# A change to a kernel

A Trainium2 kernel in raw Bass. Each change is traced through the code before it is run; then its result is given, and at the end why.

## The inputs

From the reference program:

~~~python
D_MODEL = 1024
BATCH = 1
SEQ = 512
DEPTH = 1
CHUNK = 64
N_LEFT_CHUNKS = 8
BAND = (N_LEFT_CHUNKS + 1) * CHUNK
ATT_HEADS = 8
ATT_HEAD_DIM = 64
D_ATT = ATT_HEADS * ATT_HEAD_DIM
D_CONV = D_MODEL // 2
CONV_WIDTH = 3
MAX_REL = 128
N_REL = 2 * MAX_REL + 1
EPS = 1e-6
NEG_BIG = -1e30
IN_SIZES = (D_ATT, D_ATT, D_ATT, D_ATT, D_CONV, D_CONV, D_CONV, D_CONV, D_MODEL, D_MODEL)
IN_COLS = sum(IN_SIZES)
IN_SPLITS = tuple(int(s) for s in np.cumsum(IN_SIZES)[:-1])
DEPTH_2 = 2
HEAD_DIM = 128
N_HEADS_A = 4
A_WIDTH = N_HEADS_A * HEAD_DIM
IDX_HEADS = 8
IDX_DIM = 64
IDX_TOPK_MAX = 256
N_HEADS_B = 4
GLA_DK = 64
GLA_DV = 128
GLA_GATE_RANK = 16
GLA_TAU = 16.0
B_WIDTH = N_HEADS_B * GLA_DV
N_HEADS_C = 8
C_WIDTH = N_HEADS_C * HEAD_DIM
SB_QBLOCK = 128
ROPE_THETA = 500000.0
ROPE_FRACTION = 4
D_FF = 4 * D_MODEL
N_EVEN = (DEPTH_2 + 1) // 2
N_ODD = DEPTH_2 // 2
AB_PROJ = sum(AB_SIZES)
_drawn_inputs = setup_inputs
def setup_inputs(seed=0):
    out = dict(first_inputs(seed))
    for name, value in second_inputs(seed + 1).items():
        if name != "x":
            out[name + "_2"] = value
    return out
def setup_inputs(seed=0):
    import zlib
    import numpy as np
    out = dict(_drawn_inputs(seed))
    spreads = {}
    factors = {'rel_bias': 4.642,
     'conv_b': 4.54,
     'gq_a_2': 8.0,
     'gk_a_2': 8.0,
     'b_gate_2': 2.978,
     'g_gla_2': 6.639,
     'gq_c_2': 8.0,
     'gk_c_2': 8.0}
    for name, (base, spread) in spreads.items():
        noise = np.random.default_rng([zlib.crc32(name.encode()), seed]).standard_normal(out[name].shape)
        drawn = base * np.exp(spread * noise) if base else spread * noise
        out[name] = __import__('jax').numpy.asarray(drawn.astype(out[name].dtype))
    for name, factor in factors.items():
        out[name] = (out[name] * factor).astype(out[name].dtype)
    return out
~~~

## The kernel

This version passes the check below. Parts that the changes do not touch are left out, as marked.

~~~python
from contextlib import ExitStack
import numpy as np
import concourse.bass as bass
from concourse import mybir
P = 128
S = 512
D = 1024
KC = D // P
NT = S // P
TW = 256
CH = 64
NCH = S // CH
# ... lines 13 to 51 left out
class Part:
# ... lines 53 to 56 left out
    def __init__(self, f, p):
        self.f, self.p, self.g = f, p, 4 * f + p
        self.first, self.last = p == 0, p == 3
        self.halves = 2 * PRODUCTS * self.g
        self.adds = (4 * ADDS + 2) * f + ADDS * p
    def buffer(self, role):
        if role in self.BEFORE:
            return self.buffer(self.BEFORE[role])
        return self.START[role] if self.first else Part(self.f, self.p - 1).buffer(self.PART_BEFORE[role])
# ... lines 66 to 101 left out
        self.eng, self.sem, self.done, self.k, self.i, self.per = eng, sem, 0, 0, None, 0
# ... lines 103 to 107 left out
    def step(self, ins):
        ins.then_inc(self.sem, 1)
        if self.i is None:
            self.done += 1
            self.eng.wait_ge(self.sem, self.done)
        else:
            self.k += 1
            self.eng.wait_ge(self.sem, self.i * self.per + (self.done + self.k))
def build(nc, xT, wst, upq_d, quart_d, par_d, wg_d, rb_d, small_d, mask_d, tab_d, tok_d, gain_d, twice_d, out):
    with ExitStack() as ctx:
# ... lines 118 to 122 left out
        def sem(name):
            return ctx.enter_context(nc.semaphore(name))
# ... lines 125 to 135 left out
        wide = sb("wide", [P, 16, S])
# ... lines 137 to 149 left out
        cols = sb("cols", [P, 56])
        iw = sb("iw", [P, NT, 8])
        top8 = sb("top8", [P, 3, 8])
        ps = {b: ctx.enter_context(nc.psum_tensor(f"ps_{b}", [P, S], F))
              for b in ("G0", "G1", "C0", "C1", "C2", "AV", "ST", "SX")}
        ident = small[:, C_ID:C_ID + P]
        bias = tabs[:].rearrange("p a n -> p (a n)").rearrange("p (h n) -> p h n", h=8)
        nmax, ssum, rsum, eps_c, one_r = cols[:, 0:4], cols[:, 4:8], cols[:, 8:12], cols[:, 12:13], cols[:, 13:14]
        gq_scaled = cols[:, 14:15]
        rt = cols[:, 24:28]
        TOKEN_ROOT, token_r2, minus_r2 = (cols[:, 16:20], cols[:, 20:24], cols[:, 28:32]), cols[:, 44:48], cols[:, 48:52]
        gain2 = sb("gain2", [P, KC])
        acc = [fb[:, n, :] for n in range(2)]
        ROOT = (tmp[:, 5, :], tmp[:, 6, :], tmp[:, 7, :])
        LAST_ROOT = (wide[:, 14, :], wide[:, 15, :], PTB[:, S:2 * S])
        sq_parts = [(oh[:, 6 + n, :], ol[:, 6 + n, :]) for n in range(2)]
        far_eps = wide[:, 7, :]
        final_y = SbB[:, 832:1088], PTB[:, 1024:1280]
        z_tanh = (tmp[:, 2, :], tmp[:, 3, :], tmp[:, 4, :], tmp[:, 6, :])
        tokn = sb("tokn", [P, 48])
        eps4, gain_qk = tokn[:, 0:4], tokn[:, 4:6]
        TOK = [tuple(tokn[:, 8 + 20 * n + 4 * j:12 + 20 * n + 4 * j] for j in range(5)) for n in range(2)]
        turn_c, turn_s = SbB[:, 0:256], SbB[:, 256:512]
        tok_tab, tok_gain = SbB[:, 512:768], SbB[:, 768:832]
        bfar = cols[:, 16:24]
        twice, twice_swapped = Sb[64:128, 512:640], Sb[64:128, 640:768]
        two_masks = small[:, C_SN:C_SN + P].rearrange("p (a n) -> p a n", a=1).to_broadcast([P, 2, P])
        def diagonals(x):
            return (x[:, 0:2 * S].rearrange("p (a n) -> p a n", a=2)[:, :, 0:P],
                    x[:, 1280 - S:1280].rearrange("p (a n) -> p a n", a=2)[:, :, P:2 * P])
        loaded, par_in = sem("loaded"), sem("par_in")
        h_in = [sem(f"h_in{k}") for k in range(KC)]
        raw_full = [sem(f"raw_full{s}") for s in range(2)]
        raw_half = [sem(f"raw_half{s}") for s in range(2)]
        weight_in = [sem(f"weight_in{c}") for c in range(KC)]
        x_half, first_hi, first_lo, z_set = (sem(n) for n in ("x_half", "first_hi", "first_lo", "z_set"))
        part_hi, part_lo, part_used = sem("part_hi"), sem("part_lo"), sem("part_used")
        third_tile_hi, third_tile_lo = sem("third_tile_hi"), sem("third_tile_lo")
        w_hi, w_lo = sem("w_hi"), sem("w_lo")
        done = {b: sem(f"done_{b}") for b in ps}
        moved = {b: sem(f"moved_{b}") for b in ps}
        consts_set, dve_set = sem("consts_set"), sem("dve_set")
        pool_step = sem("pool_step")
        dve_step, act_step = sem("dve_step"), sem("act_step")
        tanh_set, v_set = sem("tanh_set"), sem("v_set")
        s_max, s_exp, s_rec, p_ready = sem("s_max"), sem("s_exp"), sem("s_rec"), sem("p_ready")
        cat_lo, y_lo = sem("cat_lo"), sem("y_lo")
        hid_set, value_sums = sem("hid_set"), sem("value_sums")
        buffer_in, weight_sums = [sem(f"buffer_in{b}") for b in range(6)], sem("weight_sums")
        s2_first, s2_second, s4_in, t2_in, t4_in = (sem(n) for n in ("s2_first", "s2_second", "s4_in", "t2_in", "t4_in"))
        n_set, x_hi, x_lo, op_hi, op_lo = (sem(n) for n in ("n_set", "x_hi", "x_lo", "op_hi", "op_lo"))
        x_t2, x_sums = sem("x_t2"), sem("x_sums")
        kept, joined = sem("kept"), sem("joined")
        half_hi, half_lo, half_done = sem("half_hi"), sem("half_lo"), sem("half_done")
        row_hi, row_lo, second_pair_hi, second_pair_lo = (sem(n) for n in (
            "row_hi", "row_lo", "second_pair_hi", "second_pair_lo"))
        s1_hi, s1_lo, s4_hi, s4_lo = (sem(n) for n in ("s1_hi", "s1_lo", "s4_hi", "s4_lo"))
        second_hi, next_hi, acc_added = sem("second_hi"), sem("next_hi"), sem("acc_added")
        y_turned, h_new, h_turned, acc_from_h = (sem(n) for n in ("y_turned", "h_new", "h_turned", "acc_from_h"))
        h_final = sem("h_final")
        tok_in, turn_set, twice_in = sem("tok_in"), sem("turn_set"), sem("twice_in")
        q_sq, q_ms, q_y0, q_y, q_norm, q_rot, q_turn = (sem(n) for n in (
            "q_sq", "q_ms", "q_y0", "q_y", "q_norm", "q_rot", "q_turn"))
        third_hi, third_lo = sem("third_hi"), sem("third_lo")
        sq_whole, sq_low = sem("sq_whole"), sem("sq_low")
        sq_ready, sq_added, sq_used, acc_set = (sem(n) for n in ("sq_ready", "sq_added", "sq_used", "acc_set"))
        masks_set, rt_set = sem("masks_set"), sem("rt_set")
        r_set, carried = sem("r_set"), sem("carried")
        st_x, st_y, st_applied = sem("st_x"), sem("st_y"), sem("st_applied")
        n_f, n_hi, n_lo = sem("n_f"), sem("n_hi"), sem("n_lo")
        tables_in = sem("tables_in")
        rope_x, rope_c, rope_out, x_set = sem("rope_x"), sem("rope_c"), sem("rope_out"), sem("x_set")
        idx_acc = sem("idx_acc")
        g_log, g_scan, g_exp, g_prod, g_silu = (sem(n) for n in ("g_log", "g_scan", "g_exp", "g_prod", "g_silu"))
        sp_log, a_ready, diag_set, last_diag_set = (sem(n) for n in ("sp_log", "a_ready", "diag_set", "last_diag_set"))
        ob_lo = sem("ob_lo")
        o_set, o_hi = sem("o_set"), sem("o_hi")
        stored = sem("stored")
        def passed(eng, sem_, n):
            eng.wait_ge(sem_, n + 1)
        use, count = {}, {}
        def book(bank, key):
            use[key] = (bank, count.get(bank, 0))
            count[bank] = count.get(bank, 0) + 1
        MIX = (("C0", "C1", "C2"), ("ST", "SX", "AV"))
        MIX_Sb, MIX_PT = (Sb, SbB), (PT, PTB)
        def side(hd):
            return 1 if hd in (11, 19) else 0
        def book_scores(hd):
            for b, bank in enumerate(MIX[side(hd)]):
                book(bank, ("score", hd, b))
        def book_turns(hd):
            for b, bank in enumerate(MIX[side(hd)]):
                book(bank, ("turn", hd, b))
        MIX_MAX, MIX_SUM, MIX_REC = (nmax, cols[:, 32:36]), (ssum, cols[:, 36:40]), (rsum, cols[:, 40:44])
# ... lines 245 to 330 left out
        GAIN = [par[:, b:b + KC] for b in (G_NORM, G_FINAL)] + [gain2] + [par[:, b:b + KC] for b in (G_FFN0, G_MIX1, G_FFN1)]
# ... lines 332 to 348 left out
        x_t1_sum = s1
# ... lines 350 to 360 left out
        XT1, XT4, X22 = ((in_h[:, 0, :, :], in_h[:, 1, :, :]), (in_h[:, 2, :, :], in_h[:, 3, :, :]),
                         (in_tmp[:, 0, :, :], in_tmp[:, 1, :, :]))
        def quadrant(row, tokens, n=None):
            x = slice(TW, S) if tokens == 0 else slice(0, TW)
            lo = 1 - row
            if n is None:
                return wide[:, lo:8:2, x]
            return wide[:, 4 * n + lo:4 * n + lo + 3:2, x]
# ... lines 369 to 504 left out
        def _(pe):
# ... lines 506 to 519 left out
            def three(o, ah, al, bh, bl, first, last):
                mm(o, ah, bh, start=first, stop=False)
# ... lines 522 to 533 left out
            def project_some(st, k, xh, xl, chunks, first, last):
                o = take_block(st, k) if first else ps[f"G{st.bank(k)}"]
                s, col = st.slot(k // 2), k % 2 * P
                for c in chunks:
                    ins = three(o[:], wh[s][:, c, col:col + P], wl[s][:, c, col:col + P], xh[:, c, :], xl[:, c, :],
                                first and c == chunks[0], last and c == chunks[-1])
# ... lines 540 to 1127 left out
            def layer(f):
                for p in range(4):
                    pt = Part(f, p)
                    g = pt.g
                    def x_first(c):
                        if pt.first:
                            pe.wait_ge(x_lo, 8 * f + c + 1)
                    def x_second(c):
                        if pt.first:
                            pe.wait_ge(x_lo, 8 * f + 4 + c + 1)
                    def turns_first(c):
                        if pt.first and c >= 2:
                            turn_h(f, 2 + c)
                    def turns_second(c):
                        if pt.first and c < 2:
                            turn_h(f, 6 + c)
                    def token_sums(c):
                        if pt.first and c == 2:
                            pe.wait_ge(acc_from_h, 8 * f + 7)
                            token_stat((3, 5)[f])
                    def operand(n):
                        if pt.first:
                            pe.wait_ge(op_lo, 4 * f + n)
                    if pt.first:
# ... lines 1152 to 1158 left out
                    if not pt.first:
# ... lines 1160 to 1164 left out
                    operand(1)
                    up_product(pt, 2, UX, False, XT2, between=token_sums)
                    if pt.first:
# ... lines 1168 to 1170 left out
                    operand(2)
                    up_product(pt, 3, UY, True, XT3)
                    pe.wait_ge(kept, 8 * g + 4)
                    operand(3)
                    up_product(pt, 4, UX, False, XT1)
                    pe.wait_ge(kept, 8 * g + 6)
                    operand(4)
                    up_product(pt, 5, UY, False, XT4)
                    pe.wait_ge(joined, 6 * g + 4)
# ... lines 1180 to 1188 left out
                    pe.wait_ge(joined, 6 * g + 6)
                    product(pt, 0, X, True, first_row)
                    if pt.first:
                        pe.wait_ge(st_applied, STAT[("norm", (3, 5)[f])] + 1)
                    product(pt, 1, V, pt.first, second_row)
# ... lines 1194 to 1240 left out
        def _(act):
            A = nc.scalar.activation
            chain = Tally(act, act_step)
# ... lines 1244 to 1252 left out
            def copy_out(dst, st, k, scale=1.0, src=lambda o: o[:], bank=None):
                o = ready_block(st, k)
                o = o if bank is None else ps[bank]
                A(dst, src(o), ACT.Copy, scale=scale).then_inc(moved[f"G{st.bank(k)}"], 1)
            def square(key, src):
# ... lines 1258 to 1261 left out
                A(sq_parts[key[1] % 2][0] if high else sq[:, q % 2, :], src, ACT.Square).then_inc(sq_ready, 1)
            def rsqrt(key, root=ROOT):
                y, y2, ms = root
                act.wait_ge(st_x, STAT[key] + 1)
                chain.step(A(y, ms, ACT.Ln))
                chain.step(A(y, y, ACT.Exp, scale=-0.5))
                A(y2, y, ACT.Square).then_inc(st_y, 1)
# ... lines 1269 to 1272 left out
            def feed(n, c, odd):
                if not isinstance(c, int):
                    act.sem_inc(carried, 1)
                A(chunk(mh, c), chunk(h, c), ACT.Copy, scale=col_at(GAIN[n], c)).then_inc(n_hi, 1)
                for a in range(2 if n == 2 else 1):
# ... lines 1278 to 1281 left out
                    A(sq[:, (SQ[("norm", n)] + b) % 2, :], chunk(h, c), ACT.Square,
                      scale=col_at(GAIN[1], c) if a else 1.0).then_inc(sq_ready, 1)
            def feed_up(f, c, odd):
                n, i = (3, 5)[f], c % 4
                x = slice(0, TW) if c >= 4 else slice(TW, S)
                A(wide[:, 2 * i:2 * i + 2, x], h[:, c, :].rearrange("p (a n) -> p a n", a=2), ACT.Copy,
                  scale=GAIN[n][:, c:c + 1]).then_inc(n_set, 1)
                if c >= 4:
                    A(X22[0][:, i, :], h[:, c, 0:TW], ACT.Copy, scale=GAIN[n][:, c:c + 1])
                A((X21 if c >= 4 else X11)[0][:, i, :], h[:, c, TW:S], ACT.Copy, scale=GAIN[n][:, c:c + 1]).then_inc(
                    x_hi, 1)
                act.wait_ge(sq_added, c + (ADD_OF[n] - 1))
                A(sq[:, (SQ[("norm", n)] + odd) % 2, :], h[:, c, :], ACT.Square).then_inc(sq_ready, 1)
            def weight_half(pt, k, a):
# ... lines 1296 to 1304 left out
                if k > 1 or not pt.first:
                    act.wait_ge(half_done, pt.half(k - 2, a))
                A(flat(wh[pt.slot(k)])[:, x], weights_of(pt, role)[:, x], ACT.Copy).then_inc(half_hi, 1)
            def exp_scores(hh, at):
                a = side(hh)
                for t in range(NT):
                    act.wait_ge(s_max, at(t))
# ... lines 1312 to 1321 left out
            def first_square(c):
                A(wide[:, c, :], h[:, c, :], ACT.Square).then_inc(sq_ready, 1)
# ... lines 1324 to 1326 left out
            for c in range(KC):
# ... lines 1328 to 1330 left out
                if c == 0:
                    act.wait_ge(par_in, 16)
                    act.wait_ge(x_half, 16)
                    A(mh[:, 0, 0:TW], h[:, 0, 0:TW], ACT.Copy, scale=GAIN[0][:, 0:1]).then_inc(first_hi, 1)
                act.wait_ge(h_in[c], 16)
                A(mh[:, c, half:S], h[:, c, half:S], ACT.Copy, scale=GAIN[0][:, c:c + 1]).then_inc(n_hi, 1)
# ... lines 1337 to 1350 left out
            def tanh_half(dst, st, k):
                return A(dst, ready_block(st, k)[:], ACT.Tanh, scale=0.5)
# ... lines 1353 to 1356 left out
            def token_values(t, o):
                return A(wide[:, 8:16:2, t * P:(t + 1) * P], o[:].rearrange("p (j n) -> p j n", j=4), ACT.Copy,
                         scale=rt[:, t:t + 1])
# ... lines 1360 to 1373 left out
            for k in range(4):
# ... lines 1375 to 1378 left out
                A(z_tanh[k], wide[:, 2 * k + 9, :], ACT.Tanh, scale=0.5).then_inc(tanh_set, 1)
# ... lines 1380 to 1456 left out
            def values_out(dst, st, k, half):
                o = ready_block(st, k)
                for a in range(2):
                    t = 2 * half + a
                    last = A(dst[:, a * TW:(a + 1) * TW], o[:, a * TW:(a + 1) * TW], ACT.Copy, scale=rt[:, t:t + 1])
                last.then_inc(moved[f"G{st.bank(k)}"], 1)
            def index_relu(n):
# ... lines 1464 to 1468 left out
                A(sq[:, n % 2, 0:w], bank_of(("idx", n))[:, 0:w], ACT.Relu, scale=0.125).then_inc(
# ... lines 1470 to 1472 left out
            for p in range(2):
# ... lines 1474 to 1480 left out
                chain.step(A(tmp[:, 3, :], tmp[:, 2, :], ACT.Abs))
                chain.step(A(tmp[:, 3, :], tmp[:, 3, :], ACT.Exp, scale=-1.0))
                A(tmp[:, 3, :], tmp[:, 3, :], ACT.Ln, bias=1.0).then_inc(g_log, 1)
                for k in range(6):
# ... lines 1485 to 1489 left out
                    if k == 1:
                        act.wait_ge(g_scan, 3 * p + 1)
                        A(eb, tmp[:, 3, :], ACT.Exp, scale=1 / 16).then_inc(g_exp, 1)
                        act.wait_ge(g_scan, 3 * p + 2)
                        A(qm, tmp[:, 2, :], ACT.Exp, scale=1 / 16).then_inc(g_exp, 1)
                        A(km, tmp[:, 2, :], ACT.Exp, scale=-1 / 16).then_inc(g_exp, 1)
                        act.wait_ge(g_scan, 3 * p + 3)
                        A(kd, kd, ACT.Exp, scale=1 / 16).then_inc(g_exp, 1)
# ... lines 1498 to 1502 left out
                    elif k == 4:
# ... lines 1504 to 1512 left out
                        A(tmp[:, 5, :], Sb[:, 512:1024], ACT.Tanh, scale=0.5).then_inc(g_silu, 1)
# ... lines 1514 to 1523 left out
                A(PTB[:, 0:S], tmp[:, 4, :], ACT.Tanh, scale=0.5).then_inc(g_silu, 1)
# ... lines 1525 to 1527 left out
            def attention_group(name, g, hd, prev, qk0, soft):
# ... lines 1529 to 1541 left out
                def softplus(hh, banks):
# ... lines 1543 to 1547 left out
                    chain.step(last)
                    chain.step(A(x, x, ACT.Exp, scale=-1.0))
# ... lines 1550 to 1559 left out
                def raw_block(k):
# ... lines 1561 to 1568 left out
                    for r in range(4):
                        x = slice(r * P, (r + 1) * P)
                        ins = A(whole[:, x], tmp[:, k, x], ACT.Square, accum_out=ss[:, r:r + 1])
                    ins.then_inc(q_sq, 1)
                def root_block(k):
# ... lines 1574 to 1576 left out
                    chain.step(A(y0, ms, ACT.Ln))
                    chain.step(A(y0, y0, ACT.Exp, scale=-0.5))
                    A(y2, y0, ACT.Square).then_inc(q_y0, 1)
                def scale_block(k):
# ... lines 1581 to 1583 left out
                    for r in range(4):
                        x = tmp[:, k, r * P:(r + 1) * P]
                        ins = A(x, x, ACT.Copy, scale=y[:, r:r + 1])
                    ins.then_inc(q_norm, 1)
                def upright_out(hh):
                    for a, key in enumerate((("qT", hh), ("kT", hh))):
                        ready(act, key)
                        release(A(wide[:, 8 + 2 * (hh % 2) + a, :], bank_of(key)[:], ACT.Copy, scale=gain_qk[:, a:a + 1]), key)
# ... lines 1592 to 1673 left out
                    split(st, 0)
                else:
                    split(st, 0)
                    weights(prev)
                    evac_qk(0, 0)
                    exponential(prev)
                evac_qk(1, 1)
                rsqrt(("qk", qk0))
                if prev is not None:
                    turn(prev)
                split(st, 1)
                evac_qk(2, 2)
                rsqrt(("qk", qk0 + 1))
                if prev is not None:
                    weights(prev + 1)
                evac_qk(3, 3)
                split(st, 2)
                if prev is not None:
                    exponential(prev + 1)
                values_out(wide[:, (3 if g % 2 else 12), :], st, 4, 0)
                rsqrt(("qk", qk0 + 2))
                if prev is not None:
                    turn(prev + 1)
                values_out(wide[:, (4 if g % 2 else 13), :], st, 5, 1)
                if not soft and g == 3:
                    act.wait_ge(raw_full[s], so_.tile_use(1) * 16 + 16)
                    passed(act, done["G1"], so_.block_use(0))
                    A(wh[s][:, :KC // 2, :], raw[s][:, :KC // 2, :], ACT.Copy).then_inc(third_hi, 1)
                rsqrt(("qk", qk0 + 3))
            for g in range(2):
                attention_group("dsa", g, 8 + 2 * g, 6 + 2 * g if g else None, 0, True)
            attention_group("dsa", 2, None, 10, 0, True)
            out_projection("outab", 3)
            def layer(f):
                for p in range(4):
                    pt = Part(f, p)
                    g = pt.g
                    def hi(k, a):
                        weight_half(pt, k, a)
                    def from_h(i):
                        act.wait_ge(h_turned, 8 * f + i + 1)
                        A(accumulator(i % 4, i // 4), ps[BANK_H[i % 4]][:], ACT.Copy).then_inc(acc_from_h, 1)
                    def keep(k, banks, row, tokens):
                        act.wait_ge(half_done, pt.half(k, 1))
                        for n in range(2):
                            A(quadrant(row, tokens, n), ps[banks[n]][:].rearrange("p (c n) -> p c n", c=2),
                              ACT.Copy).then_inc(kept, 1)
                    def squared(row, tokens, at, scale):
                        act.wait_ge(joined, 6 * g + at)
                        q = quadrant(row, tokens)
                        chain.step(A(q, q, ACT.Relu, scale=scale))
                        A(q, q, ACT.Square).then_inc(hid_set, 1)
                    def operand(x, src, sem_, n, scale=1.0):
                        act.wait_ge(sem_, n)
                        A(x[0], src, ACT.Copy, scale=scale).then_inc(op_hi, 1)
                    if pt.first:
                        passed(act, done["G1"], END_BLOCKS[f] // 2)
                    hi(1, 0)
                    hi(1, 1)
                    if pt.first:
# ... lines 1734 to 1739 stand in the diff
                    if pt.first:
                        from_h(6)
                        act.wait_ge(x_sums, 12 * f + 4)
                    keep(0, UX, 0, 0)
                    hi(2, 1)
                    if pt.first:
                        from_h(7)
# ... lines 1747 to 1754 stand in the diff
                        act.wait_ge(op_lo, 4 * f + 2)
                    keep(2, UX, 1, 0)
                    hi(4, 1)
                    if pt.first:
                        operand(XT4, quadrant(0, 1), x_sums, 12 * f + 12)
                    hi(5, 0)
                    keep(3, UY, 1, 1)
                    hi(5, 1)
                    if pt.first:
                        rsqrt(("norm", (3, 5)[f]), TOKEN_ROOT)
                    hi(6, 0)
                    hi(6, 1)
                    squared(1, 1, 4, -1.0)
                    act.wait_ge(hid_set, 5 * g + 2)
                    A(ring_hi[:, 0, :, :], quadrant(1, 1), ACT.Copy).then_inc(row_hi, 1)
                    hi(7, 0)
                    hi(7, 1)
                    squared(1, 0, 6, -1.0)
                    hi(8, 0)
                    act.wait_ge(half_done, pt.half(6, 1))
                    if pt.first:
                        act.wait_ge(op_lo, 4 * f + 4)
                    for n in range(2):
                        A(quadrant(0, 1, n), ps[UX[n]][:].rearrange("p (c n) -> p c n", c=2), ACT.Relu).then_inc(kept, 1)
                    for n in range(2):
                        q = quadrant(0, 1, n)
                        act.wait_ge(kept, 8 * g + 7 + n)
                        A(q, q, ACT.Square).then_inc(hid_set, 1)
                        act.wait_ge(hid_set, 5 * g + 4 + n)
                        A(ring_hi[:, 1, 2 * n:2 * n + 2, :], q, ACT.Copy).then_inc(row_hi, 1)
                    hi(8, 1)
                    hi(9, 0)
                    hi(9, 1)
                    for c in range(4):
                        act.wait_ge(value_sums, 16 * g + 3 * c + 3)
                        A(ring_hi[:, 2:4, c, :], wide[:, 2 * c, :].rearrange("p (s n) -> p s n", s=2), ACT.Copy,
                          scale=-1.0).then_inc(second_pair_hi, 1)
                    hi(10, 0)
                    hi(10, 1)
                    A(ring_hi[:, 0, :, :], s1, ACT.Copy).then_inc(s1_hi, 1)
                    hi(11, 0)
                    hi(11, 1)
                    for a in range(2):
                        act.wait_ge(value_sums, 16 * g + 12 + 2 * a + 2)
                        A(ring_hi[:, 1:3, 2 * a:2 * a + 2, :].rearrange("p s c n -> p c s n"),
                          wide[:, 4 * a + 1:4 * a + 4:2, :].rearrange("p c (s n) -> p c s n", s=2), ACT.Copy).then_inc(s4_hi, 1)
                    hi(12, 0)
                    hi(12, 1)
                    hi(13, 0)
                    hi(13, 1)
                    if not pt.last:
                        for a in range(2):
                            weight_half(Part(f, p + 1), 0, a)
                if f:
                    return
                st = Step("stick", 0)
                def stick_half(k, a, sem_):
                    s, x = st.slot(k), slice(4 * a, 4 * a + 4)
                    act.wait_ge(raw_full[s], st.tile_use(k) * 16 + 16)
                    act.wait_ge(half_done, pt.half(12 + k, a))
                    A(wh[s][:, x, :], raw[s][:, x, :], ACT.Copy).then_inc(sem_, 1)
                stick_half(0, 0, next_hi)
                stick_half(0, 1, w_hi)
                act.wait_ge(sq_used, STAT[("norm", 4)])
                for c in range(KC):
                    act.wait_ge(h_new, c + 1)
                    feed(4, c, c % 2)
                    if c == 1:
                        stick_half(1, 0, second_hi)
                    if c == 2:
                        stick_half(1, 1, w_hi)
            layer(0)
            for g in range(4):
                attention_group("stick", g, 12 + 2 * g, 10 + 2 * g if g else None, 8 + 4 * g, False)
            attention_group("stick", 4, None, 18, 0, False)
            out_projection("outc", 5)
            layer(1)
        @block.gpsimd
        def _(pool):
# ... lines 1834 to 1942 left out
            def enter(f):
# ... lines 1944 to 1946 left out
                def difference(c):
                    pool.wait_ge(n_set, 8 * f + c + 1)
                    g.tensor_tensor(x_t1_sum[:, c, :], wide[:, 2 * c + 1, TW:S], wide[:, 2 * c, TW:S], ALU.subtract).then_inc(
                        x_sums, 1)
# ... lines 1951 to 1954 left out
                    add_squares(n, c, c % 2)
                    if c < 4:
                        difference(c)
                    if c == 0:
                        weight_in(pt, "a11", "s1")
                    if c < 2:
                        weight_sum(s3, a11, s1_, range(4 * c, 4 * c + 4))
                    if c == 2:
                        weight_in(pt, "a22")
                        pool.wait_ge(weight_sums, 8 * pt.g + 2)
                    if c in (2, 3):
                        weight_sum(s1_, s1_, a22, range(4 * c - 8, 4 * c - 4))
                    if c == 5:
                        second_sum(pt)
                for c in range(4):
                    pool.wait_ge(n_set, 8 * f + 5 + c)
                    b12 = wide[:, 2 * c, TW:S]
                    g.tensor_tensor(b12, wide[:, 2 * c, 0:TW], b12, ALU.subtract).then_inc(x_sums, 1)
                pool.wait_ge(x_t2, f + 1)
                for c in range(4):
                    b21 = wide[:, 2 * c + 1, 0:TW]
                    g.tensor_tensor(b21, x_t2_sum[:, c, :], b21, ALU.subtract).then_inc(x_sums, 1)
            enter(0)
            def layer(f):
                for p in range(4):
                    pt = Part(f, p)
                    n, sums = pt.g + 1, 16 * pt.g
                    s2, s4 = weights_of(pt, "s2"), weights_of(pt, "a12")
                    t1_, t3, b22, b11 = (weights_of(pt, r) for r in ("t1", "t3", "b22", "b11"))
                    t2, t4 = weights_of(pt, "t2"), weights_of(pt, "b21")
                    def value_sum(k, dst, x, y, op):
                        g.tensor_tensor(dst, x, y, op).then_inc(value_sums, 1)
                    def halves(c):
                        return (wide[:, 2 * c, 0:TW], wide[:, 2 * c, TW:S],
                                wide[:, 2 * c + 1, 0:TW], wide[:, 2 * c + 1, TW:S])
                    pool.wait_ge(half_lo, pt.half(1, 1))
                    pool.wait_ge(s2_first, 16 * n)
                    pool.wait_ge(s2_second, 16 * n)
                    g.dma_start(s4, s2, accum_op=ALU.add).then_inc(s4_in, 16)
                    weight_in(pt, "t1", "b22")
                    pool.wait_ge(half_lo, pt.half(4, 1))
                    weight_sum(t3, b22, t1_)
                    weight_in(pt, "t2")
                    pool.wait_ge(weight_sums, 8 * n - 2)
                    g.dma_start(t2, t3, accum_op=ALU.add).then_inc(t2_in, 16)
                    weight_in(pt, "b11")
                    weight_sum(t1_, t1_, b11)
                    pool.wait_ge(hid_set, 5 * pt.g + 3)
                    pool.wait_ge(row_lo, 3 * pt.g + 1)
                    if pt.g:
                        pool.wait_ge(s1_lo, pt.g)
                    if pt.first:
                        pool.wait_ge(op_lo, 4 * f + 3)
                    for c in range(4):
                        a11, a21, _, a22 = halves(c)
                        value_sum(3 * c, s1[:, c, :], a22, a21, ALU.subtract)
                        value_sum(3 * c + 1, a21, a21, a11, ALU.subtract)
                        pool.wait_ge(value_sums, sums + 3 * c + 2)
                        value_sum(3 * c + 2, a11, a11, s1[:, c, :], ALU.add)
                    pool.wait_ge(half_lo, pt.half(8, 1))
                    pool.wait_ge(t2_in, 16 * n)
                    g.dma_start(t4, t2, accum_op=ALU.add).then_inc(t4_in, 16)
                    pool.wait_ge(value_sums, sums + 12)
                    for c in range(4):
                        a11, _, a12, _ = halves(c)
                        pool.wait_ge(row_lo, 3 * pt.g + c // 2 + 2)
                        value_sum(12 + c, a12, a11, a12, ALU.subtract)
                    if not pt.last:
                        nx = Part(f, p + 1)
                        weight_in(nx, "a11", "s1")
                        pool.wait_ge(half_lo, pt.half(11, 1))
                        weight_sum(weights_of(nx, "s3"), weights_of(nx, "a11"), weights_of(nx, "s1"))
                        second_sum(nx)
                        weight_in(nx, "a22")
                        weight_sum(weights_of(nx, "s1"), weights_of(nx, "s1"), weights_of(nx, "a22"))
                if not f:
                    clear(4)
                    for c in range(KC):
                        add_squares(4, c, c % 2)
            layer(0)
            def only_earlier(hh):
                for n, x in enumerate(diagonals(MIX_PT[side(hh)])):
                    settled(pool, ("turn", hh, n + 1))
                    g.tensor_tensor(x, x, two_masks, ALU.mult).then_inc(diag_set, 1)
            for n in range(16):
                st, q = Step("stick", n // 4), SQ[("qk", 8 + n)]
                whole, (hi, lo) = sq[:, q % 2, :], sq_parts[n % 2]
                stands(pool, st, n % 4)
                g.tensor_tensor(whole, tmp[:, n % 2, :], tmp[:, n % 2, :], ALU.mult).then_inc(sq_whole, 1)
                pool.wait_ge(sq_whole, n + 1)
                pool.wait_ge(sq_ready, q + 1)
                if n >= 2:
                    pool.wait_ge(sq_used, STAT[("qk", 8 + n)] - 1)
                g.tensor_tensor(lo, whole, hi.bitcast(F), ALU.subtract).then_inc(sq_low, 1)
                if n > 4 and n % 2:
# ... lines 2050 to 2063 left out
        def _(dve):
            v = nc.vector
            chain = Tally(dve, dve_step)
            step = chain.step
# ... lines 2068 to 2121 left out
            def reciprocals(a, at):
                dve.wait_ge(s_exp, at)
# ... lines 2124 to 2201 left out
            with dve.Fori(0, 4) as i:
                st = Step("mix1", i)
                chain.loop(i, 8)
# ... lines 2205 to 2260 left out
            chain.end(4)
            with dve.Fori(0, 2) as i:
                st = Step("join1", i)
                chain.loop(i, 8)
                for t in range(2):
                    for c in range(2):
                        k = 4 * t + 2 * c
                        n = 2 * t + c
                        def at(x, base):
# ... lines 2270 to 2272 left out
                        stt(out=fb[:, 0, :], in0=at(wide, 8), scalar=1.0, in1=ready_block(st, k),
                            op0=ALU.add, op1=ALU.mult).then_inc(moved[f"G{st.bank(k)}"], 1)
                        moved_block(stt(out=fb[:, 1, :], in0=at(wide, 0), scalar=1.0, in1=ready_block(st, k + 1),
# ... lines 2276 to 2280 left out
                        step(ts(at(nh, 0), fb[:, 0, :], 0.5, None, ALU.mult))
                        stt(out=at(nl, 0), in0=fb[:, 0, :], scalar=0.5, in1=at(nh, 0).bitcast(F), op0=ALU.mult,
                            op1=ALU.subtract).then_inc(y_lo, 1)
                        dve.wait_ge(y_lo, i * 4 + (n + 1))
            chain.end(2)
# ... lines 2286 to 2343 left out
            def final_normed(first, end):
                for c in range(first, end):
# ... lines 2346 to 2353 left out
            def token_scales(at):
                v.tensor_reduce(rt, tmp[:, 4, :].rearrange("p (t n) -> p t n", t=NT), AX, ALU.add).then_inc(rt_set, 1)
                dve.wait_ge(rt_set, at)
# ... lines 2357 to 2671 left out
                    choose(0, 1, 1)
                    sums(3)
                    choose(0, 0, 1)
                    roots(2)
                    roots(3)
                    if g:
                        final_normed(4, 6)
                    choose(0, 0, 1)
                    rotated(2)
                    rotated(3)
                    choose(0, 1, 1)
                    if g == 0:
                        assert taken[1:] == [TOPK // 8] * 3
                        step(ts(idx[:, P:1280], idx[:, P:1280], -3.2e38, NEG, ALU.is_gt, ALU.mult))
                    if prev is not None:
                        output(prev + 1)
                        final_normed(6, KC)
                    return
                apply(0)
                split(st, 1)
                apply(1)
                output(prev)
                weights(prev + 1)
                split(st, 2)
                apply(2)
                apply(3, lambda: output(prev + 1))
            for g in range(2):
                attention_group("dsa", g, 8 + 2 * g, 6 + 2 * g if g else None, 0, True)
            attention_group("dsa", 2, None, 10, 0, True)
            residual("outab", 3)
            def layer(f):
                def final_h(c):
                    dve.wait_ge(y_turned, c + 1)
                    v.tensor_copy(h[:, c, :], ps[BACK[c]][:]).then_inc(h_new, 1)
                    dve.wait_ge(h_new, c + 1)
                def subtract(hi, lo, x):
                    return tt(lo, x, hi.bitcast(F), ALU.subtract)
                for p in range(4):
                    pt = Part(f, p)
                    g = pt.g
                    def lo(k, a):
                        weight_half(pt, k, a)
                    def join(k, at, banks, row, tokens):
                        dve.wait_ge(kept, 8 * g + at)
                        dve.wait_ge(half_done, pt.half(k, 1))
                        for n in range(2):
                            q = quadrant(row, tokens, n)
                            tt(q, q, ps[banks[n]][:].rearrange("p (c n) -> p c n", c=2), ALU.add).then_inc(joined, 1)
                    def add_up(part, i, banks, t, n, scale=token_r2):
                        count = part.added(i) - 2
                        dve.wait_ge(half_done, part.half(DOWN + i, 1))
                        for b in range(2):
                            dve.wait_ge(half_done, part.half(DOWN + i, 1))
                            to = accumulator(2 * t + b, n)
                            stt(out=to, in0=ps[banks[b]][:], scalar=scale[:, 2 * t + b:2 * t + b + 1], in1=to,
                                op0=ALU.mult, op1=ALU.add).then_inc(acc_added, 1)
                        dve.wait_ge(acc_added, count + 2)
                    lo(1, 0)
                    if pt.first:
                        dve.wait_ge(n_set, 8 * f + 8)
                        dve.wait_ge(x_sums, 12 * f + 4)
                        tt(x_t2_sum, wide[:, 0:8:2, 0:TW], x_t1_sum, ALU.add).then_inc(x_t2, 1)
                    else:
                        add_up(Part(f, p - 1), 6, X, 0, 1, minus_r2)
                    lo(1, 1)
                    if pt.first:
                        dve.wait_ge(op_hi, 4 * f + 1)
                        stt(out=XT2[1], in0=x_t2_sum, scalar=-1.0, in1=XT2[0].bitcast(F), op0=ALU.mult,
                            op1=ALU.subtract).then_inc(op_lo, 1)
                    lo(2, 0)
                    lo(2, 1)
                    if pt.first:
                        dve.wait_ge(op_hi, 4 * f + 2)
                        subtract(*XT3, quadrant(1, 0)).then_inc(op_lo, 1)
                    lo(3, 0)
                    join(1, 2, UV, 0, 0)
                    lo(3, 1)
                    if pt.first:
                        dve.wait_ge(op_hi, 4 * f + 3)
                        subtract(*XT1, x_t1_sum).then_inc(op_lo, 1)
                        key, (y0, y2, ms) = ("norm", (3, 5)[f]), TOKEN_ROOT
                        dve.wait_ge(sq_used, STAT[key] + 1)
                        ts(ms, ps["ST"][:, 0:NT], 1.0 / D, EPS, ALU.mult, ALU.add).then_inc(st_x, 1)
                    lo(4, 0)
                    lo(4, 1)
                    if pt.first:
                        dve.wait_ge(op_hi, 4 * f + 4)
                        subtract(*XT4, quadrant(0, 1)).then_inc(op_lo, 1)
                    lo(5, 0)
                    lo(5, 1)
                    if pt.first:
                        step(newton(key, y0, TOKEN_ROOT))
                        step(tt(token_r2, y0, y0, ALU.mult))
                        step(ts(minus_r2, token_r2, -1.0, None, ALU.mult))
                        applied()
                        if not f:
                            v.tensor_copy(ones_r[:], ones[:]).then_inc(masks_set, 1)
                    lo(6, 0)
                    join(4, 6, UX, 1, 1)
                    lo(6, 1)
                    dve.wait_ge(row_hi, 3 * g + 1)
                    subtract(ring_hi[:, 0, :, :], ring_lo[:, 0, :, :], quadrant(1, 1)).then_inc(row_lo, 1)
                    lo(7, 0)
                    join(5, 6, UY, 1, 0)
                    lo(7, 1)
                    lo(8, 0)
                    for n in range(2):
                        x = slice(2 * n, 2 * n + 2)
                        dve.wait_ge(row_hi, 3 * g + n + 2)
                        subtract(ring_hi[:, 1, x, :], ring_lo[:, 1, x, :], quadrant(0, 1, n)).then_inc(row_lo, 1)
                    lo(8, 1)
                    lo(9, 0)
                    add_up(pt, 0, X, 0, 0)
                    lo(9, 1)
                    for c in range(4):
                        dve.wait_ge(second_pair_hi, 4 * g + c + 1)
                        stt(out=ring_lo[:, 2:4, c, :], in0=wide[:, 2 * c, :].rearrange("p (s n) -> p s n", s=2),
                            scalar=-1.0, in1=ring_hi[:, 2:4, c, :].bitcast(F), op0=ALU.mult,
                            op1=ALU.subtract).then_inc(second_pair_lo, 1)
                    lo(10, 0)
                    if pt.last:
                        add_up(pt, 1, V, 0, 0)
                    lo(10, 1)
                    dve.wait_ge(s1_hi, g + 1)
                    subtract(ring_hi[:, 0, :, :], ring_lo[:, 0, :, :], s1).then_inc(s1_lo, 1)
                    lo(11, 0)
                    add_up(pt, 2, X, 1, 0)
                    lo(11, 1)
                    for a in range(2):
                        dve.wait_ge(s4_hi, 2 * g + a + 1)
                        subtract(ring_hi[:, 1:3, 2 * a:2 * a + 2, :].rearrange("p s c n -> p c s n"),
                                 ring_lo[:, 1:3, 2 * a:2 * a + 2, :].rearrange("p s c n -> p c s n"),
                                 wide[:, 4 * a + 1:4 * a + 4:2, :].rearrange("p c (s n) -> p c s n", s=2)).then_inc(s4_lo, 1)
                    lo(12, 0)
                    add_up(pt, 3, Y, 1, 1, minus_r2)
                    lo(12, 1)
                    lo(13, 0)
                    add_up(pt, 4, X, 1, 1, minus_r2)
                    lo(13, 1)
                    if not pt.last:
                        weight_half(Part(f, p + 1), 0, 0)
                        add_up(pt, 5, Y, 1, 0)
                        weight_half(Part(f, p + 1), 0, 1)
                if f:
                    add_up(pt, 5, Y, 1, 0)
                    for b in range(2):
                        dve.wait_ge(half_done, pt.half(DOWN + 6, b))
                        to = accumulator(b, 1)
                        stt(out=to, in0=ps[X[b]][:], scalar=minus_r2[:, b:b + 1], in1=to, op0=ALU.mult,
                            op1=ALU.add).then_inc(acc_added, 1)
                    return
                st = Step("stick", 0)
                def stick_half(k, a, sem_, n):
# ... lines 2825 to 2955 left out
~~~

## The check

Each version is built for the chip and then run in the instruction-level simulator with its race detector on. The run must end, and the outputs must be finite and agree with the reference within bounds. A version can fail by a data race, a semaphore race, a deadlock, NaN or inf, wrong values, a read of memory that it has not written, or a refusal by the build. The simulator fills memory that was never written with NaN and refuses most reads of bytes that still belong to an earlier tile.

## Change 1, to the kernel above

~~~diff
--- before.py
+++ after.py
@@ -1734,6 +1734,7 @@
                         for i in range(4):
                             from_h(i)
                         operand(XT2, x_t2_sum, x_t2, f + 1, -1.0)
+                        operand(XT1, x_t1_sum, x_sums, 12 * f + 4)
                         from_h(4)
                         from_h(5)
                     hi(2, 0)
@@ -1747,8 +1748,6 @@
                         operand(XT3, quadrant(1, 0), x_sums, 12 * f + 8)
                     hi(3, 0)
                     hi(3, 1)
-                    if pt.first:
-                        operand(XT1, x_t1_sum, x_sums, 12 * f + 4)
                     squared(0, 0, 2, 1.0)
                     hi(4, 0)
                     if pt.first:
~~~

### Trace

1. Hunk one adds `operand(XT1, x_t1_sum, x_sums, 12 * f + 4)` on ScalarE after the XT2 operand and before `from_h(4)`. It writes XT1[0] = `in_h[:, 0]`, reads s1, and raises `op_hi`. Hunk two removes the same call, with its `pt.first` guard, from between `hi(3, 1)` and `squared(0, 0, 2, 1.0)`. No shape, bank, constant or allocation changes.

2. Can the new wait be met so early? The preceding operand waits `x_t2 >= f + 1`. VectorE raises that only after `dve.wait_ge(x_sums, 12 * f + 4)`. The same `x_sums` value is therefore already reached for f=0 (4) and f=1 (16). The four `difference(c)` results in s1 exist, and this wait cannot block.

3. Is s1 overwritten before either reader finishes? GpSimd's later `value_sum(3 * c, s1[:, c, :], ...)` follows `pool.wait_ge(op_lo, 4 * f + 3)`. The third op_lo is VectorE's `subtract(*XT1, x_t1_sum)`, itself after `op_hi >= 4f+3`. At that value ScalarE has completed its first three operand copies, XT1 included. That wait closes the s1 question.

4. Does writing XT1[0] early hit a live reader of in_h? The alias of `in_h`, the body of `turn_h` and the earlier buffers' definitions are left out. Whether `from_h(3)` is enough protection for that storage cannot be settled from the printed lines, so nothing rests on it.

5. The increments of `op_hi` need recounting. For f=0, p=0, the old ScalarE order was XT2 -> 1, XT3 -> 2, XT1 -> 3, XT4 -> 4. The new order is XT2 -> 1, XT1 -> 2, XT3 -> 3, XT4 -> 4. For f=1 the values are 5, 6, 7, 8 with the same exchange. The total per layer stays four, and p=1 to 3 add none.

6. VectorE was not changed. Its first wait, `op_hi >= 4f+1`, still covers XT2[0]. Its second is `dve.wait_ge(op_hi, 4 * f + 2)` followed by `subtract(*XT3, quadrant(1, 0)).then_inc(op_lo, 1)`. With f=0, value 2 now comes from XT1. XT3[0], which this subtract reads as `hi`, is written by the copy that gives value 3.

7. Could another wait order XT3[0] before that subtract? The preceding VectorE work is `lo(2, 0)` and `lo(2, 1)`, the low parts of the weight halves. Their waits inside `weight_half` are left out. The strongest matching ScalarE event would be `hi(2, 1)`, and ScalarE issues `from_h(7)` and then `operand(XT3, quadrant(1, 0), x_sums, 12 * f + 8)` only after it. A wait for that half says nothing about the later copy. The later `hi(3, 0)` would cover it, but `lo(3, 0)` stands after the subtract. No printed edge joins the XT3 copy to its VectorE reader; the two engines have separate streams, and the Trainium skill's architecture overview says they run in parallel and synchronize only through semaphores. The suspicion stands: a write of XT3[0] and a read of XT3[0] are unordered.

8. The consumer on TensorE inherits the fault through the low part. `operand(2)` waits `op_lo >= 4f+2`, then `up_product(pt, 3, UY, True, XT3)` uses both parts. That op_lo value is now raised by a subtract that did not wait for XT3[0]. A low part made from old bytes could give wrong values.

9. The remaining operands: VectorE's third wait `4f+3` implies the second copy, so XT1[0] is complete. The fourth wait `4f+4` still belongs to XT4. ScalarE's later `act.wait_ge(op_lo, 4 * f + 2)` and `4 * f + 4` remain reachable, since VectorE's waits are all met by the four unchanged increments. No cycle appears. `op_hi` is raised by ScalarE alone in its own order, so the fault is in the data that a count stands for rather than in competing increments.

10. Ranking: the missing order between ScalarE's XT3[0] copy and VectorE's XT3 subtract exists on every schedule, first in layer(0), part 0. Wrong values would be only a consequence of it. The reuse of in_h is open but not needed. The forecast is that the race detector reports a data race on the XT3 high buffer.

Verdict before the run: it fails with a data race (chance of passing: 3 in 100).

### Result

The version failed with a data race.

~~~text
RaceCondition: Single-core race (core 0)
READ(wide) without proper synchronization with prior op WRITE(wide) which is Pool instruction #231, but this READ is only synchronized with Pool instructions through #224.
Prior Instruction I-12372 :  PL TensorTensor wait:S[n_set]>=7 out=[dt.float32@wide_set+2304:[[8192, 128], [1, 256]]] in=[dt.float32@wide_set+2048:[[8192, 128], [1, 256]], dt.float32@wide_set+2304:[[8192, 128], [1, 256]]] op=AluOpType.subtract  update:S[x_sums]++1
Current Instruction I-14675 : DVE TensorTensor wait:S[op_hi]>=2 out=[dt.float32r@cl_set+3072:[[4096, 128], [1, 1024]]] in=[dt.float32@wide_set+256:[[8192, 128], [1024, 4], [1, 256]], dt.float32@ch_set+3072:[[4096, 128], [1, 1024]]] op=AluOpType.subtract  update:S[op_lo]++1
~~~

## Trying a fix

Step 6 found it: the DVE subtract waiting `op_hi` >= 2 stops at XT1's copy. Its read of `wide` also loses Pool #231, the `x_sums` subtract under `n_set` >= 7, being ordered only through #224. XT3's copy, which waits `x_sums` 8, is increment 3.

~~~diff
--- before.py
+++ after.py
@@ -2741,5 +2741,5 @@
                     lo(2, 1)
                     if pt.first:
-                        dve.wait_ge(op_hi, 4 * f + 2)
+                        dve.wait_ge(op_hi, 4 * f + 3)
                         subtract(*XT3, quadrant(1, 0)).then_inc(op_lo, 1)
                     lo(3, 0)
~~~

Increment 4f+3 is raised by XT3's copy, which waits `x_sums` 12f+8, so both `wide` and XT3's high part are ordered before the subtract. VectorE waits for the same copy as before the change, so no cycle appears, and the order of `op_lo` stays as its readers expect. The remaining risk is XT1's early write into `in_h`: if that likely overlies `h`, `from_h(3)` should cover the turns of its first half. Chance of passing: 86 in 100.

The patched version passed the check.

The pass confirms that waiting for XT3's own increment closes the reported race and adds no deadlock; the patched version was not run on a chip. The patch cures the fault without extra order and keeps the early XT1 copy. VectorE's XT1 subtract still comes after XT3's, so its own wait for `4 * f + 3` is now already met. The forecast's overlay of `in_h` on `h` guesses at left-out lines; the pass does not show it.

## Why change 1 failed

A wait on a shared count stands for the increments in ScalarE's issue order, not for a buffer; that follows from the code. Before the change, count 2 was XT3's copy, and that copy's own wait on `x_sums` carried the Pool writes of `quadrant(1, 0)` to VectorE. The Trainium skill's architecture overview says engines synchronize only through semaphores, so a chip can read stale data as well. The failing version was not run on one.

The trace in hindsight. Steps 5 to 7 decided it: the recount of `op_hi` against the unchanged VectorE wait holds.

Step 10 is false in "the race detector reports a data race on the XT3 high buffer". The report names `wide`. Steps 6 and 7 examined the subtract's `hi` input and left its `quadrant(1, 0)` input untested, although its order rested on the same count.

Step 7 compared weight halves while the waits inside `weight_half` are left out; the message confirms for the Pool write that nothing there supplied the order. Step 4's doubt about `in_h` was not settled by the failing run. The patched version keeps the early write and passed, so the check found no race there, though the storage itself is still not printed.

To carry over. When an operation that increments a shared counting semaphore is moved past another one, recount which operation each waiter's value now stands for. For every input of the waiter, including those ordered only through the producer's own wait, check that the new chain still reaches the writer.
